# A change to a kernel

A Trainium2 kernel in raw Bass. Each change is traced through the code before it is run; then its result is given, and at the end why.

## The inputs

From the reference program:

~~~python
D_MODEL = 1024
BATCH = 1
SEQ = 256
DEPTH = 2
BRANCH_W = D_MODEL // 2
N_BRANCH = 3
SB_HDIM = 64
SB_HEADS = BRANCH_W // SB_HDIM
SB_QBLOCK = 128
MB_HDIM = 64
MB_HEADS = BRANCH_W // MB_HDIM
MB_BLOCK = 256
MB_TOPK = 3
MB_QCHUNK = 16
ROPE_THETA = 500000.0
ROPE_DIM = MB_HDIM // 4
ML_HEADS = 4
ML_HDIM = BRANCH_W // ML_HEADS
ML_CHUNK = 64
CONV_W = 4
N_GROUPS = 4
EXPERTS_PER_GROUP = 8
N_EXPERTS = N_GROUPS * EXPERTS_PER_GROUP
EXPERT_TOPK = 2
D_EXPERT = D_MODEL // 4
RMS_EPS = 1e-6
P_IN = 10 * BRANCH_W + 2 * ML_HEADS + N_BRANCH * D_MODEL
kernel_name = "hybrid_sb_moba_mlstm_hmoe"
_drawn_inputs = setup_inputs
def setup_inputs(seed: int = 0) -> dict:
    key = jax.random.key(seed)
    ks = jax.random.split(key, 20)
    def nrm(k, shape, scale):
        return jax.random.normal(k, shape, jnp.float32) * scale
    x = nrm(ks[0], (BATCH, SEQ, D_MODEL), 1.0)
    start = jax.random.randint(ks[1], (BATCH,), 0, 4096, dtype=jnp.int32)
    positions = (start[:, None] + jnp.arange(SEQ, dtype=jnp.int32)[None, :]).astype(jnp.int32)
    norm1_g = 1.0 + nrm(ks[2], (DEPTH, D_MODEL), 0.02)
    w_in = nrm(ks[3], (DEPTH, D_MODEL, P_IN), D_MODEL ** -0.5)
    qn_g = 1.0 + nrm(ks[4], (DEPTH, MB_HDIM), 0.02)
    kn_g = 1.0 + nrm(ks[5], (DEPTH, MB_HDIM), 0.02)
    conv_w = nrm(ks[6], (DEPTH, CONV_W, 2 * BRANCH_W), CONV_W ** -0.5)
    i_bias = nrm(ks[7], (DEPTH, ML_HEADS), 0.1)
    f_bias = jnp.linspace(3.0, 6.0, ML_HEADS, dtype=jnp.float32)[None, :] + nrm(ks[8], (DEPTH, ML_HEADS), 0.1)
    ml_gate_b = jnp.concatenate([i_bias, f_bias], axis=-1)
    w_branch = nrm(ks[9], (DEPTH, N_BRANCH, BRANCH_W, D_MODEL), BRANCH_W ** -0.5)
    w_out = nrm(ks[10], (DEPTH, D_MODEL, D_MODEL), D_MODEL ** -0.5)
    norm2_g = 1.0 + nrm(ks[11], (DEPTH, D_MODEL), 0.02)
    w_rg = nrm(ks[12], (DEPTH, D_MODEL, N_GROUPS), D_MODEL ** -0.5)
    b_rg = nrm(ks[13], (DEPTH, N_GROUPS), 0.01)
    w_re = nrm(ks[14], (DEPTH, D_MODEL, N_EXPERTS), D_MODEL ** -0.5)
    b_re = nrm(ks[15], (DEPTH, N_EXPERTS), 0.01)
    w1 = nrm(ks[16], (DEPTH, N_EXPERTS, D_MODEL, D_EXPERT), D_MODEL ** -0.5)
    w3 = nrm(ks[17], (DEPTH, N_EXPERTS, D_MODEL, D_EXPERT), D_MODEL ** -0.5)
    w2 = nrm(ks[18], (DEPTH, N_EXPERTS, D_EXPERT, D_MODEL), D_EXPERT ** -0.5)
    return {"x": x, "positions": positions, "norm1_g": norm1_g, "w_in": w_in,
            "qn_g": qn_g, "kn_g": kn_g, "conv_w": conv_w, "ml_gate_b": ml_gate_b,
            "w_branch": w_branch, "w_out": w_out, "norm2_g": norm2_g,
            "w_rg": w_rg, "b_rg": b_rg, "w_re": w_re, "b_re": b_re,
            "w1": w1, "w3": w3, "w2": w2}
def setup_inputs(seed=0):
    import zlib
    import numpy as np
    out = dict(_drawn_inputs(seed))
    spreads = {}
    factors = {'qn_g': 3.537, 'kn_g': 6.375, 'b_rg': 8.0, 'b_re': 6.714}
    for name, (base, spread) in spreads.items():
        noise = np.random.default_rng([zlib.crc32(name.encode()), seed]).standard_normal(out[name].shape)
        drawn = base * np.exp(spread * noise) if base else spread * noise
        out[name] = jnp.asarray(drawn.astype(out[name].dtype))
    for name, factor in factors.items():
        out[name] = (out[name] * factor).astype(out[name].dtype)
    return out
~~~

## The kernel

This version passes the check below. Parts that the changes do not touch are left out, as marked.

~~~python
from contextlib import ExitStack
import numpy as np
import concourse.bass as bass
from concourse import mybir
ALU = mybir.AluOpType
ACT = mybir.ActivationFunctionType
AX = mybir.AxisListType
F32 = mybir.dt.float32
# ... lines 9 to 14 stand in the diff
NT = SEQ // P
NK = D // P
# ... lines 17 to 20 left out
ML_HEADS = 4
# ... lines 22 to 25 left out
NEG = -1e30
NG, NE, FE = 4, 32, D // 4
NR = NG + NE
EPG = NE // NG
CHUNK = 512
# ... lines 31 to 34 left out
BATCH = 8
HALF = BATCH // 2
BATCHES = NE // BATCH
PAIRS = NE // 2
# ... lines 39 to 45 stand in the diff
EXP_LN, SILU = "natural_log_exp_and_others", "silu_and_others"
# ... lines 47 to 57 left out
def bc(ap, axis, count):
    shape = list(ap.shape)
    shape.insert(axis, count)
    return ap.unsqueeze(axis).broadcast_to(shape)
class Chain:
    def __init__(self, eng, sem):
        self.eng, self.sem, self.n = eng, sem, 0
    def mark(self, ins):
        self.n += 1
        ins.then_inc(self.sem, 1)
        return self.n
    def until(self, n):
        self.eng.wait_ge(self.sem, n)
    def after(self, ins):
        self.until(self.mark(ins))
# ... lines 73 to 87 left out
class Region:
    def __init__(self, nc, at, end):
        self.nc, self.at, self.end = nc, at, end
    def sb(self, name, shape, dt=F32):
        tile = self.nc.alloc_sbuf_tensor_at(name, shape, dt, offset=self.at)
        self.at += -(-int(np.prod(shape[1:])) * (2 if dt == BF16 else 4) // 32) * 32
        assert self.at <= self.end, (name, self.at, self.end)
        return tile
    def part(self, size):
        self.at += size
        assert self.at <= self.end, (self.at, self.end)
        return Region(self.nc, self.at - size, self.at)
    def again(self):
        return Region(self.nc, self.at, self.end)
def tensors(nc, ctx):
# ... lines 103 to 106 left out
    end = nc.sbuf_usable_end // 32 * 32
# ... lines 108 to 113 stand in the diff
    t.eps, t.junk = sb("eps", [P, 1]), sb("junk", [P, 1])
    t.fold, t.index, t.index_i = sb("fold", [P, SLOTS]), sb("index", [P, NE]), sb("index_i", [P, NE], I32)
    t.slot_no = sb("slot_no", [P, SLOTS])
    t.in_group, t.in_group_i = sb("index_in_group", [P, NE]), sb("index_in_group_i", [P, NE], I32)
# ... lines 118 to 121 left out
    t.sq = sb("sum_sq", [P, NT, 3])
    t.msum = sb("sum_sq_both", [P, NT])
    t.wr, t.br = sb("w_router", [P, NK, NR]), sb("b_router", [P, NR])
    t.tri_bf, t.ones_bf = sb("tri_strict_bf", [P, P], BF16), sb("ones_bf", [P, P], BF16)
# ... lines 126 to 128 left out
    t.ring_a = sb("weight_ring", [P, MIX_RING, UNIT])
# ... lines 130 to 132 left out
    sb = one.again().sb
# ... lines 134 to 140 left out
    sb = one_b.sb
    units_one = sb("units_over_attention", [P, 4, UNIT])
    t.act1, t.u = sb("silu_h1", [P, 2, SLOTS]), sb("h3_weighted", [P, 2, SLOTS])
# ... lines 144 to 153 stand in the diff
    r = two.again()
    t.aT = [r.sb(f"xnT_{n}", [P, NK, SEQ], F32R) for n in ("high", "low")]
# ... lines 156 to 161 left out
    once_selT = r.again().sb("unit_over_selectT", [P, UNIT])
# ... lines 163 to 165 left out
    once_XT1 = r.again().sb("unit_over_XT1", [P, UNIT])
    XT1 = r.sb("XT1", [P, NK, BATCH * SLOTS])
    t.wif, t.ifT = r.again().sb("w_if", [P, NK, SLOTS]), Region(nc, r.at + 1024, two.end).sb("if_by_feature", [P, SEQ])
    units_gate = r.sb("unit_over_gates", [P, UNIT])
# ... lines 170 to 182 stand in the diff
    t.ring_a_at, t.split_at = [10, 11, 6, 8], 12
    three = whole.again()
    t.slot_i = three.again().sb("slot_no_i", [P, SLOTS], I32)
    sb = three.again().sb
    t.ta, t.tb, t.tw = sb("attn_a", [P, 4, 384]), sb("attn_b", [P, 4, 384]), sb("attn_w", [P, 4, 384])
    t.convw, t.convr = sb("conv_w", [P, 4 * 2 * NC]), sb("conv_rows", [4 * 2 * NC, P])
    sb = spare.sb
# ... lines 190 to 198 left out
    sb = r.sb
    t.xT = three.again().sb("xT_router", [P, NK, SEQ])
    t.XT = [sb("XT0", [P, NK, BATCH * SLOTS]), XT1]
    sel_at = r.at
    t.sel, t.selw = sb("select", [P, NT, BATCH, 2, SLOTS], F32R), sb("select_weighted", [P, NT, BATCH, SLOTS])
# ... lines 204 to 207 left out
    t.ps_a = ctx.enter_context(nc.psum_tensor("ps_a", [P, 4, 512], F32))
# ... lines 209 to 214 stand in the diff
    return t
def mixer_unit(sp, t, d, l, u, sem):
    kind, c = STREAM[u // 2]
    h = u % 2
    if kind == "in":
        src = d.w_in[l].rearrange("(k p) n -> p k n", p=P)[:, 4 * h:4 * h + 4, c:c + CHUNK]
    elif kind == "branch":
# ... lines 222 to 228 stand in the diff
def setup(nc, t, d):
    E = t.expert_sems
    squared, rs_ready, ach = E("next_sum_sq"), E("next_rstd"), E("next_act_chain")
    xs_ready = E("next_x_scaled")
    constants, pos_in, x_in = t.constants, t.pos_in, t.x_in
    FILLED, NUMBERED, MASKED = 8, 11, 16
# ... lines 235 to 244 stand in the diff
        for buf, v in fills:
            nc.gpsimd.memset(buf[:, :], v).then_inc(constants, 1)
        nc.gpsimd.iota(t.index_i[:, :], pattern=[[1, NE]], base=0, channel_multiplier=0).then_inc(constants, 1)
        nc.gpsimd.iota(t.slot_i[:, :], pattern=[[1, SLOTS]], base=1, channel_multiplier=0).then_inc(constants, 1)
        nc.gpsimd.iota(t.in_group_i[:, :], pattern=[[0, NG], [1, EPG]], base=0, channel_multiplier=0).then_inc(constants, 1)
        pool.wait_ge(constants, FILLED)
        for buf, cmp, row, part, fill in [
# ... lines 252 to 255 left out
                (t.neg_mask, ALU.is_ge, -1, 1, NEG)]:
            nc.gpsimd.affine_select(out=buf[:, :], in_=buf[:, :], compare_op=cmp, fill=fill, base=0,
# ... lines 258 to 264 stand in the diff
        ch = Chain(act, ach)
        nc.scalar.preload_act_table_set(EXP_LN)
        for tt in range(NT):
            act.wait_ge(x_in[tt], 16)
            nc.scalar.activation(t.xs[:, tt, :], t.x[:, tt, :], ACT.Square,
                                 accum_out=t.msum[:, tt:tt + 1]).then_inc(squared, 1)
# ... lines 271 to 275 left out
        for tt in range(NT):
            nc.scalar.activation(t.xs[:, tt, CHUNK:], t.x[:, tt, CHUNK:], ACT.Copy,
                                 scale=t.rs[:, tt:tt + 1]).then_inc(ach, 1)
    def run_vector(dve):
# ... lines 280 to 284 left out
        for to, ints in ((t.in_group, t.in_group_i), (t.index, t.index_i), (t.slot_no, t.slot_i)):
            v.tensor_copy(to[:, :], ints[:, :])
        dve.wait_ge(rs_ready, 1)
        for tt in range(NT):
            v.tensor_scalar(t.xs[:, tt, 0:CHUNK], t.x[:, tt, 0:CHUNK], t.rs[:, tt:tt + 1], None,
                            ALU.mult).then_inc(xs_ready, 1)
        dve.wait_ge(constants, MASKED)
# ... lines 292 to 298 stand in the diff
    ch.after(v.tensor_copy(t.pos[:, :], t.pos_i[:, :]))
    ch.after(v.tensor_tensor(t.ang[:, :, :], bc(t.pos[:, :], 2, ROT), bc(t.freq[:, :], 1, NT), ALU.mult))
# ... lines 301 to 308 left out
        ch.after(v.scalar_tensor_tensor(out=t.ang[:, :, :], in0=t.turn[:, :, :], scalar=-c,
                                        in1=t.ang[:, :, :], op0=ALU.mult, op1=ALU.add))
    ch.after(v.tensor_scalar(t.turn[:, :, :], t.ang[:, :, :], np.pi / 2, -two_pi, ALU.is_gt, ALU.mult))
    ch.after(v.scalar_tensor_tensor(out=t.turn[:, :, :], in0=t.ang[:, :, :], scalar=np.pi / 2,
                                    in1=t.turn[:, :, :], op0=ALU.add, op1=ALU.add))
# ... lines 314 to 316 left out
def layer(nc, t, d, l):
    S = t.mixer_sems
    last_layer = l == DEPTH - 1
# ... lines 320 to 350 left out
    ang_ready, trig_ready = S("angles_ready"), S("trig_ready")
    dch, ach = S("dve_chain"), S("act_chain")
# ... lines 353 to 363 stand in the diff
    unit_used, y_first = S("unit_used"), S("y_first_half")
    sel_ready, selw_ready = S("select_ready"), S("weighted_ready")
# ... lines 366 to 385 stand in the diff
    banks, gathers = 0, 0
# ... lines 387 to 414 left out
    for p in range(PAIRS):
        last = p == PAIRS - 1
# ... lines 417 to 428 left out
        if last:
# ... lines 430 to 442 stand in the diff
    outputs(PAIRS - 1)
# ... lines 444 to 454 left out
    def place_of(n):
        return ONCE_UNITS.index(n) if n in ONCE_UNITS else ONCE + turn[n] % RING
    def unit_buf(n):
        return t.once[ONCE_UNITS.index(n)] if n in ONCE_UNITS else t.ring[turn[n] % RING]
    def load_unit(sp, n):
        kind, e = order[n]
        src = {"w1": d.w1, "w3": d.w3, "w2": d.w2}[kind][l, e].rearrange("(p k) n -> p (k n)", p=P)
        sp.dma_start(unit_buf(n), src).then_inc(unit_in[place_of(n)], 16)
    def arrived(eng, n):
        eng.wait_ge(unit_in[place_of(n)], 16 * (1 if n in ONCE_UNITS else turn[n] // RING + 1))
    def mixer_begins(eng, of):
        eng.wait_ge(t.mixer_cleared, of * len(t.mixer_sems.runs()))
# ... lines 467 to 475 stand in the diff
        def split_last(u):
            sp.wait_ge(lo_ready, 2 * (u + 1))
        def units_ahead(u):
# ... lines 479 to 494 left out
            elif u == MIX_UNITS - 1:
# ... lines 496 to 513 left out
                for i in range(12, RING):
                    sp.wait_ge(part_used, MIX_PARTS - SPLITS + 2 * ((i - 12) // 2 + 1))
# ... lines 516 to 521 stand in the diff
                for src, dst in [
# ... lines 523 to 560 left out
        if not last_layer:
            mixer_begins(sp, l + 1)
            load_gain1(sp, t, d, l + 1)
            for u in range(MIX_RING):
                for at in (t.ring_a_at[u], t.split_at)[:1 if u else 2]:
                    sp.wait_ge(unit_used, max(c for n, c in enumerate(used) if place_of(n) == ONCE + at))
                mixer_unit(sp, t, d, l + 1, u, t.ahead[u])
        else:
# ... lines 569 to 579 stand in the diff
# ... lines 580 to 582 left out
        pool.wait_ge(xhi, NK)
        pool.wait_ge(xn_split, NK)
# ... lines 585 to 595 left out
        if not last_layer:
            pool.wait_ge(rows_given, 4)
# ... lines 598 to 603 stand in the diff
        mm, tr = nc.tensor.matmul, nc.tensor.transpose
# ... lines 605 to 775 left out
        def branch(b, halves=(0, 1)):
# ... lines 777 to 818 left out
        def idle_work(count):
            for _ in range(count):
                mm(ps_y[:, 0, 0:P], t.ident[:, :], t.ones[:, :], start=True, stop=True)
# ... lines 822 to 824 left out
        for b in range(2):
# ... lines 826 to 829 left out
            last.then_inc(x_tr, 1)
        for q in range(2, PARTS):
            last = out_tile(q)
# ... lines 833 to 839 stand in the diff
# ... lines 840 to 843 left out
# ... lines 844 to 850 stand in the diff
# ... lines 851 to 853 left out
# ... lines 854 to 877 stand in the diff
# ... lines 878 to 895 left out
        def first_rows():
            for tt in range(NT):
# ... lines 898 to 903 stand in the diff
# ... lines 904 to 909 left out
        def hidden(e, n):
# ... lines 911 to 917 left out
            for w in range(2):
# ... lines 919 to 922 left out
                for i in range(2):
                    for c in range(TILES):
                        ins = mm(ps_h[c * SLOTS:(c + 1) * SLOTS, w * FE:(w + 1) * FE], xT[:, 2 * c + i, slots],
                                 unit[:, 2 * c + i, :], start=w == 0 and i == 0, stop=i == 1,
                                 skip_group_check=True)
                        if i == 1:
                            ins.then_inc(unit_used, 1)
        def outputs(p, n):
# ... lines 931 to 934 left out
# ... lines 935 to 940 stand in the diff
                        c = 2 * e + j
                        w2 = unit_buf(n + e)[:, j * D + n2 * 512:j * D + (n2 + 1) * 512]
                        mm(ps_y[c * SLOTS:(c + 1) * SLOTS, n2, :], t.hid[p % 2][:, e, j, :], w2, start=True,
                           stop=True, skip_group_check=True).then_inc(done, 1)
# ... lines 945 to 947 left out
        with pe.Fori(0, rounds) as r:
            for what, arg in steps:
# ... lines 950 to 953 left out
                elif what == "first":
                    bank = first_step_bank(arg)
                    if arg == 0:
# ... lines 957 to 962 stand in the diff
                    kind, k = STEPS[i]
                    if uses:
                        pe.wait_ge(taken, uses)
# ... lines 966 to 974 left out
                    last.then_inc(given, 1)
# ... lines 976 to 991 stand in the diff
                            last.then_inc(s_done, 1)
                elif what == "hT":
                    e, uses = arg
                    pe.wait_ge(h_copied, e + 1)
                    if uses:
                        pe.wait_ge(taken, uses)
# ... lines 998 to 1011 left out
    def run_scalar(act):
        ch = Chain(act, ach)
        A = nc.scalar.activation
# ... lines 1015 to 1145 left out
        for half in range(2):
            split(2)
            act.wait_ge(merged, 5 + half)
            A(aT[0][:, 4 * half:4 * half + 4, :], gates[:, NC + 4 * half:NC + 4 * half + 4, :],
              ACT.Copy).then_inc(merged_hi, 1)
        split(8)
        def rstd(tt, summed, done):
            act.wait_ge(summed, tt + 1)
# ... lines 1154 to 1163 stand in the diff
            return b.rearrange("p (k q) -> p k q", k=NK)
# ... lines 1165 to 1175 stand in the diff
            act.wait_ge(rs_ready, tt + 1)
            act.wait_ge(xg_ready[tt], parts)
# ... lines 1178 to 1198 stand in the diff
            for k in range(6):
# ... lines 1200 to 1206 left out
        with act.Fori(0, rounds) as r:
            for what, arg in steps:
# ... lines 1209 to 1238 left out
                elif what == "hT":
# ... lines 1240 to 1243 left out
                    A(t.act1[:, :, :], ps_x[:, 0:2 * SLOTS].rearrange("p (j s) -> p j s", j=2),
                      ACT.Silu).then_inc(silu_h, 1)
                elif what == "y":
                    p, n = arg
                    for n2 in range(2):
                        act.wait_ge(*((y_first, TILES * (p + 1)), (unit_used, used[n]))[n2])
                        if p:
# ... lines 1251 to 1257 stand in the diff
                first_rows()
        if not last_layer:
# ... lines 1260 to 1268 stand in the diff
            act.wait_ge(next_rs, 1)
            mixer_begins(act, l + 1)
            for tt in range(NT):
                A(xs[:, tt, CHUNK:], t.x[:, tt, CHUNK:], ACT.Copy, scale=t.rs[:, tt:tt + 1]).then_inc(next_chain, 1)
    def run_vector(dve):
        ch = Chain(dve, dch)
# ... lines 1275 to 1379 left out
        split(12)
# ... lines 1381 to 1386 stand in the diff
        for q in range(2):
            dve.wait_ge(mb_sq, q + 1)
            v.tensor_reduce(hss[:, q, :], xs[:, q, :].rearrange("p (h n) -> p h n", n=HD), AX.X,
                            ALU.add).then_inc(mb_ss, 1)
# ... lines 1391 to 1414 left out
        def merge(b, half):
# ... lines 1416 to 1422 left out
            ins = v.tensor_tensor(gb, ps, gb, ALU.mult)
            if b:
                ch.after(ins)
                ins = v.tensor_tensor(g0, g0, gb, ALU.add)
# ... lines 1427 to 1431 left out
        ch.after(v.scalar_tensor_tensor(out=ta[:, :, :], in0=psA[:, :, 0:384], scalar=float(ML_HD) ** -0.5,
                                        in1=ta[:, :, :], op0=ALU.mult, op1=ALU.mult))
# ... lines 1434 to 1464 left out
        def sum_squares(tt, squared, count, done):
            dve.wait_ge(squared, count)
            v.tensor_tensor(t.msum[:, tt:tt + 1], t.sq[:, tt, 0:1], t.sq[:, tt, 1:2], ALU.add).then_inc(done, 1)
        def low(tt):
            dve.wait_ge(xn_hi_done, tt + 1)
            v.scalar_tensor_tensor(out=t.xn_lo[tt][:, :], in0=t.xg[tt][:, :], scalar=t.rs[:, tt:tt + 1],
                                   in1=t.xn_hi[tt][:, :].bitcast(F32), op0=ALU.mult,
                                   op1=ALU.subtract).then_inc(xn_lo_done, 1)
        def logits_out(tt):
            dve.wait_ge(logits_done, tt + 1)
# ... lines 1475 to 1480 stand in the diff
        dve.wait_ge(out_parts, 1)
        add_out(0, out[1][:, 0, :], slice(CHUNK, D))
        group_x(0, slice(CHUNK, D), 2)
# ... lines 1484 to 1542 stand in the diff
            "p (t e) -> p t e", t=NT), scalar=1.0, in1=t.A[:, :, :], op0=ALU.add, op1=ALU.mult))
# ... lines 1544 to 1555 left out
        def first_rows():
            for k in (6, 7):
                dve.wait_ge(rows_given, k // 2 + 1)
                ins = v.tensor_scalar(t.XT[0][:, k, :], first_bank(k), t.g2K[:, k:k + 1], None, ALU.mult)
# ... lines 1560 to 1575 stand in the diff
        ch.after(v.tensor_tensor(t.w1[:, :, :], t.w1[:, :, :], t.ohg[:, :, :], ALU.mult))
# ... lines 1577 to 1585 left out
        with dve.Fori(0, rounds) as r:
            for what, arg in steps:
# ... lines 1588 to 1595 left out
                elif what == "hT":
# ... lines 1597 to 1610 left out
                    dve.wait_ge(hid_ready, e + 1)
                elif what == "y":
                    p, _ = arg
                    for n2 in range(2):
                        dve.wait_ge(yhi_done, 2 * p + n2 + 1)
# ... lines 1616 to 1628 stand in the diff
                dve.wait_ge(go_dve, 1)
                dve.sem_clear(go_dve)
                select(0, 0)
# ... lines 1632 to 1642 stand in the diff
            mixer_begins(dve, l + 1)
            dve.wait_ge(next_rs, 1)
            for tt in range(NT):
                v.tensor_scalar(xs[:, tt, 0:CHUNK], t.x[:, tt, 0:CHUNK], t.rs[:, tt:tt + 1], None,
                                ALU.mult).then_inc(xs_ready, 1)
    return run_sync, run_gpsimd, run_tensor, run_scalar, run_vector
def build_program(nc, d):
    with ExitStack() as ctx:
        t = tensors(nc, ctx)
        stages = [setup(nc, t, d)] + [layer(nc, t, d, l) for l in range(DEPTH)]
        with nc.Block(no_gpsimd_drain=True) as block:
            @block.sync
            def _(sp):
# ... lines 1656 to 1698 left out
~~~

## The check

Each version is built for the chip and then run in the instruction-level simulator with its race detector on. The run must end, and the outputs must be finite and agree with the reference within bounds. A version can fail by a data race, a semaphore race, a deadlock, NaN or inf, wrong values, a read of memory that it has not written, or a refusal by the build. The simulator fills memory that was never written with NaN and refuses most reads of bytes that still belong to an earlier tile.

## Change 1, to the kernel above

~~~diff
--- before.py
+++ after.py
@@ -9,6 +9,7 @@
 F32R = mybir.dt.float32r
 BF16 = mybir.dt.bfloat16
 I32 = mybir.dt.int32
+U32 = mybir.dt.uint32
 P = 128
 SEQ, D = 256, 1024
 DEPTH = 2
@@ -39,7 +40,7 @@
 UNIT = 2048
 PART = UNIT // 2
 SPLITS = 6
-ONCE_UNITS = (4, 5, 9)
+ONCE_UNITS = (4, 5, 3, 21)
 MIX_RING = 4
 PARTS = 4
 TILES = P // SLOTS
@@ -108,6 +109,7 @@
     ctx.enter_context(nc.sbuf_tensor("arena", [P, (end - base) // 4], F32))
     whole = Region(nc, base, end)
     sb = whole.sb
+    once_x = whole.again().sb("unit_over_x", [P, UNIT])
     t.x = sb("x_res", [P, NT, D])
     t.ident, t.trineg, t.tri = (sb(n, [P, P]) for n in ("ident", "trineg", "tri"))
     t.neg_mask, t.ones, t.negones = (sb(n, [P, P]) for n in ("neg_mask", "ones", "negones"))
@@ -144,10 +146,9 @@
     t.lg = sb("logits", [P, NT, NR])
     t.gmax, t.gsum, t.gkmin = (sb(n, [P, NT]) for n in ("group_max", "group_sum", "group_key_min"))
     t.gexp, t.ohg, t.keyg = (sb(n, [P, NT, NG]) for n in ("group_exp", "group_pick", "group_key"))
-    t.m1, t.m2, t.kmin, t.er, t.w1, t.w2 = (sb(n, [P, NT, NG]) for n in (
-        "first_max", "second_max", "key_min", "max_ratio", "first_w", "second_w"))
-    t.em, t.key, t.oh1, t.oh2 = (sb(n, [P, NT, NE]) for n in (
-        "expert_rest", "expert_key", "first_pick", "second_pick"))
+    t.er, t.w1, t.w2 = (sb(n, [P, NT, NG]) for n in ("max_ratio", "first_w", "second_w"))
+    t.oh1, t.oh2 = (sb(n, [P, NT, NE]) for n in ("first_pick", "second_pick"))
+    t.tops, t.top_at = sb("top_logits", [P, NT, NG, EPG]), sb("top_places", [P, NT, NG, EPG], U32)
     t.A = sb("assigned", [P, NT, NE], BF16)
     t.most = sb("most_tokens", [P, 2])
     two = whole.part(73728)
@@ -170,13 +171,12 @@
     t.xs = r.again().sb("scaled_x", [P, NT, D])
     once_y = r.again().sb("unit_over_y", [P, UNIT])
     t.yhi, t.ylo = r.sb("y_hi", [P, D], F32R), r.sb("y_lo", [P, D], F32R)
-    t.ylo_sink = Region(nc, r.at - 4 * D, two.end).sb("squares_of_last_quarter", [P, CHUNK])
     spare = r.again()
     xn_first.append(r.sb("xn_first_lo", [P, D], F32R))
     t.xn_hi, t.xn_lo = ([first, second] for first, second in zip(xn_first, xn_second))
     units_split = split_buffers.sb("units_over_splits", [P, 6, UNIT])
     one_, split_ = ([b[:, i, :] for i in range(n)] for b, n in ((units_one, 4), (units_split, 6)))
-    t.once = [once_y[:, :], once_XT1[:, :], once_selT[:, :]]
+    t.once = [once_y[:, :], once_XT1[:, :], once_selT[:, :], once_x[:, :]]
     t.ring = [one_[0], one_[2], one_[1], one_[3], units_branch[:, 0, :], units_branch[:, 1, :], t.ring_a[:, 2, :],
               units_gate[:, :], t.ring_a[:, 3, :], units_branch[:, 2, :], t.ring_a[:, 0, :], t.ring_a[:, 1, :]]
     t.ring += [split_[i] for i in (0, 3, 1, 4, 2, 5)]
@@ -209,6 +209,7 @@
     t.ps_b = ctx.enter_context(nc.psum_tensor("ps_b", [P, 4, 512], F32))
     t.mixer_sems, t.expert_sems, t.lasting_sems = (Sems(nc, ctx) for _ in range(3))
     L = t.lasting_sems
+    t.first_part = L("first_part_in")
     t.ahead, t.gain_in = [L(f"mixer_units_ahead{i}") for i in range(MIX_RING)], L("gain1_in")
     t.constants, t.pos_in, t.x_in = L("constants"), L("positions_loaded"), [L(f"x_tile{i}") for i in range(NT)]
     t.mixer_cleared, t.experts_cleared = L("mixer_sems_cleared"), L("expert_sems_cleared")
@@ -222,7 +223,12 @@
         src = d.w_branch[l, c].rearrange("(c p) n -> p c n", p=P)[:, :, h * CHUNK:(h + 1) * CHUNK]
     else:
         src = d.w_out[l].rearrange("(j p) n -> p j n", p=P)[:, 4 * h:4 * h + 4, c * CHUNK:(c + 1) * CHUNK]
-    sp.dma_start(t.ring_a[:, u % MIX_RING, :].rearrange("p (k n) -> p k n", k=4), src).then_inc(sem, 16)
+    to = t.ring_a[:, u % MIX_RING, :].rearrange("p (k n) -> p k n", k=4)
+    if u == 0:
+        sp.dma_start(to[:, 0:2, :], src[:, 0:2, :]).then_inc(t.first_part, 16)
+        sp.dma_start(to[:, 2:4, :], src[:, 2:4, :]).then_inc(sem, 16)
+    else:
+        sp.dma_start(to, src).then_inc(sem, 16)
 def load_gain1(sp, t, d, l):
     sp.dma_start(t.gain1[:, :], d.norm1_g[l].rearrange("(k p) -> p k", p=P),
                  allow_slow_non_contiguous=True).then_inc(t.gain_in, 16)
@@ -235,10 +241,11 @@
     def run_sync(sp):
         for tt in range(NT):
             sp.dma_start(t.x[:, tt, :], d.x[0, tt * P:(tt + 1) * P, :]).then_inc(x_in[tt], 16)
+        mixer_unit(sp, t, d, 0, 0, t.ahead[0])
+        load_gain1(sp, t, d, 0)
+        for u in range(1, MIX_RING):
+            mixer_unit(sp, t, d, 0, u, t.ahead[u])
         sp.dma_start(t.pos_i[:, :], d.positions[0].rearrange("(t p) -> p t", p=P), allow_slow_non_contiguous=True).then_inc(pos_in, 16)
-        load_gain1(sp, t, d, 0)
-        for u in range(MIX_RING):
-            mixer_unit(sp, t, d, 0, u, t.ahead[u])
     def run_gpsimd(pool):
         fills = [(t.ones, 1.0), (t.eps, EPS), (t.ident, 0.0), (t.trineg, -1.0), (t.tri, 1.0), (t.tri_strict, 1.0),
                  (t.neg_mask, 0.0), (t.negones, -1.0)]
@@ -258,7 +265,7 @@
                                     pattern=[[row, P]], channel_multiplier=part).then_inc(constants, 1)
     def run_tensor(pe):
         pe.wait_ge(constants, 1)
-        for _ in range(10):
+        for _ in range(16):
             nc.tensor.matmul(t.ps_a[:, 0, 0:P], t.ones[:, :], t.ones[:, :], start=True, stop=True)
         pe.wait_ge(constants, MASKED)
     def run_scalar(act):
@@ -292,7 +299,6 @@
         v.tensor_copy(t.tri_bf[:, :], t.tri_strict[:, :])
         v.tensor_copy(t.ones_bf[:, :], t.ones[:, :])
         v.tensor_reduce(t.fold[:, :], t.ident[:, :].rearrange("p (c s) -> p s c", c=TILES), AX.X, ALU.add)
-        dve.wait_ge(pos_in, 16)
     return run_sync, run_gpsimd, run_tensor, run_scalar, run_vector
 def angles(nc, dve, t, chain):
     ch, v = chain, nc.vector
@@ -353,11 +359,10 @@
     router_in, wr_ready = S("router_loads"), S("router_scaled")
     out_parts, if_T = S("out_parts"), S("if_T_copied")
     xg_ready = [S("x_grouped_first"), S("x_grouped_second")]
-    x_tr, xT_first, xT_second = S("x_transposed"), S("xT_first_half"), S("xT_second_half")
+    x_tr, xT_act, xT_dve = S("x_transposed"), S("xT_by_scalar"), S("xT_by_vector")
     sq_done, msum_ready, rs_ready = S("sum_sq_done"), S("sum_sq_both"), S("rstd_ready")
-    xT_third, xT_last = S("xT_third_quarter"), S("xT_last_quarter")
-    logits_done, gexp_in, gexp_done, er_in, er_done, picked, counted = (S(n) for n in (
-        "logits_done", "group_exp_in", "group_exp_done", "ratio_in", "ratio_done", "picked", "counted"))
+    logits_done, exps_in, exps_done, picked, counted = (S(n) for n in (
+        "logits_done", "exps_in", "exps_done", "picked", "counted"))
     S = t.expert_sems
     xn_hi_done, xn_lo_done, rounds_ready = S("xn_high_done"), S("xn_low_done"), S("rounds_ready")
     unit_in = [S(f"unit_in{i}") for i in range(len(t.once) + len(t.ring))]
@@ -366,20 +371,21 @@
     rows_given, rows_act, rows_dve = S("first_rows_given"), S("first_rows_act"), S("first_rows_dve")
     first_given, first_taken, given, taken = S("first_given"), S("first_taken"), S("bank_given"), S("bank_taken")
     h_copied, silu_h, hid_ready = S("h_copied"), S("silu_h_done"), S("hid_ready")
-    yhi_done, ylo_done, s_done, s_last, x_added = (S(n) for n in (
-        "y_high_done", "y_low_done", "scattered", "last_scattered", "x_added"))
+    yhi_done, ylo_done, s_done, s_last, x_out = (S(n) for n in (
+        "y_high_done", "y_low_done", "scattered", "last_scattered", "x_out"))
+    x_in_sums, counts_read = S("x_in_sums"), S("counts_read")
     esq_done, esum_ready, next_rs = S("next_sum_sq"), S("next_sum_sq_both"), S("next_rstd")
     xs_ready, next_chain = S("next_x_scaled"), S("next_act_chain")
     round_over, stored = S("round_over"), S("stored")
     round_chain, again_chain = S("round_dve_chain"), S("again_dve_chain")
     go_pe, go_act, go_dve = S("go_on_pe"), S("go_on_act"), S("go_on_dve")
     of_a_round = [unit_used, y_first, sel_ready, selw_ready, rows_given, rows_act, rows_dve, first_given, first_taken,
-                  given, taken, h_copied, silu_h, hid_ready, yhi_done, ylo_done, s_done, s_last, x_added, round_over,
+                  given, taken, h_copied, silu_h, hid_ready, yhi_done, ylo_done, s_done, s_last, round_over,
                   round_chain, again_chain, *unit_in]
     psP, psA = t.ps_a, t.ps_b
     ps_h, ps_x, ps_y = t.ps_b[:, 0, :], t.ps_b[:, 1, :], t.ps_b[:, 2:4, :]
     logits = [psA[:, tt, 0:NR] for tt in range(NT)]
-    counts = psP[:, 3, :]
+    counts, most_of = psA[:, 3, :], psA[:, 2, 0:NE]
     SMALLS = 8
     ROUTER = 6
     order, used, steps = [], [], []
@@ -430,13 +436,13 @@
             outputs(p - 1)
         if p == 0:
             steps.extend((("first", 1), ("first", 2)))
-        elif p == 1:
-            steps.append(("first_selT", 0))
         if p:
             gather()
             if not last:
                 steps.append(("scatter", p - 1))
         hidden_T(2 * p + 1)
+        if p == 0:
+            steps.append(("first_selT", 0))
         if last:
             steps.append(("scatter", p - 1))
         select_next()
@@ -467,9 +473,9 @@
     def experts_begin(eng):
         eng.wait_ge(t.experts_cleared, (l + 1) * len(t.expert_sems.runs()))
     def first_step_bank(i):
-        return psP[:, (0, 1, 3)[i], :]
+        return psA[:, (2, 3, 2)[i], :]
     def first_bank(k):
-        return psP[:, k // 2, k % 2 * 256:(k % 2 + 1) * 256]
+        return psA[:, k // 2, k % 2 * 256:(k % 2 + 1) * 256]
     def run_sync(sp):
         def after_branch(b):
             sp.wait_ge(part_used, PARTS * (FIRST_BRANCH + b + 1))
@@ -516,6 +522,11 @@
                     if i == RING - 2:
                         load_unit(sp, ONCE_UNITS[2])
                     load_unit(sp, ring_units[i])
+                sp.wait_ge(x_in_sums, 1)
+                sp.wait_ge(xg_ready[0], 2)
+                sp.wait_ge(xg_ready[1], 3)
+                sp.wait_ge(sq_done, 5)
+                load_unit(sp, ONCE_UNITS[3])
         for u in range(MIX_RING, MIX_UNITS):
             if u == MIX_RING + 2:
                 sp.wait_ge(begun, 2)
@@ -569,11 +580,11 @@
             for n in range(2):
                 for tt in range(NT):
                     c = slice(n * CHUNK, (n + 1) * CHUNK)
-                    sp.wait_ge(x_added, 2 * n + tt + 1)
+                    sp.wait_ge(x_out, 2 * n + tt + 1)
                     sp.dma_start(d.out[0, tt * P:(tt + 1) * P, c], t.x[:, tt, c]).then_inc(stored, 16)
             sp.wait_ge(stored, 64)
     def run_gpsimd(pool):
-        pool.wait_ge(t.ahead[0], 16 * (l + 1))
+        pool.wait_ge(t.first_part, 16 * (l + 1))
         nc.gpsimd.tensor_copy(mix_buf(whi, 0), mix_raw(0)).then_inc(begun, 1)
         if l:
             pool.wait_ge(xs_ready, NT)
@@ -598,6 +609,7 @@
             pool.wait_ge(rows_act, 3)
             pool.wait_ge(selw_ready, NT)
             pool.wait_ge(unit_in[PLACES - 1], 16)
+            pool.wait_ge(unit_in[place_of(ONCE_UNITS[3])], 16)
             for run in t.mixer_sems.runs():
                 nc.gpsimd.sem_clear(run).then_inc(t.mixer_cleared, 1)
     def run_tensor(pe):
@@ -833,7 +845,7 @@
         last.then_inc(out_parts, 1)
         third_quarter(0)
         last_quarter(0).then_inc(part_used, 1)
-        pe.wait_ge(xT_first, 2)
+        pe.wait_ge(xT_act, 2)
         pe.wait_ge(wr_ready, 1)
         for tt in range(NT):
             for k in range(4):
@@ -844,7 +856,7 @@
         transposed(psA[:, 2, :], 0, 4, 4)
         third_quarter(2)
         last_quarter(2).then_inc(part_used, 1)
-        pe.wait_ge(xT_second, 1)
+        pe.wait_ge(xT_dve, 1)
         for k in range(4, NK):
             last = router(k, 0)
         last.then_inc(logits_done, 1)
@@ -854,24 +866,27 @@
         transposed(psA[:, 3, :], 1, 4, 2)
         pe.wait_ge(xm_added, 4)
         transposed(psA[:, 2, :], 1, 6, 2)
-        pe.wait_ge(xT_third, 1)
+        pe.wait_ge(xT_act, 3)
         for k in (4, 5):
             router(k, 1)
-        pe.wait_ge(xT_last, 1)
+        pe.wait_ge(xT_dve, 2)
         for k in (6, 7):
             last = router(k, 1)
         last.then_inc(logits_done, 1)
-        idle_work(12)
+        def x_to_sums(tt, n2):
+            return mm(psP[:, 2 * tt + n2, :], t.ident[:, :], t.x[:, tt, n2 * CHUNK:(n2 + 1) * CHUNK], start=True,
+                      stop=False, skip_group_check=True)
         experts_begin(pe)
+        x_to_sums(0, 0); x_to_sums(0, 1); x_to_sums(1, 0)
         pe.wait_ge(picked, 1)
         mm(counts[:, 0:2 * NE], t.tri_bf[:, :], t.A[:, :, :].rearrange("p t e -> p (t e)"), start=True, stop=True,
            skip_group_check=True)
         mm(counts[:, NE:2 * NE], t.ones_bf[:, :], t.A[:, 0, :], start=False, stop=True,
            skip_group_check=True).then_inc(counted, 1)
         for tt in range(NT):
-            last = mm(ps_x[:, 0:NE], t.ones_bf[:, :], t.A[:, tt, :], start=tt == 0, stop=tt == NT - 1)
+            last = mm(most_of, t.ones_bf[:, :], t.A[:, tt, :], start=tt == 0, stop=tt == NT - 1)
         last.then_inc(counted, 1)
-        idle_work(2)
+        x_to_sums(1, 1).then_inc(x_in_sums, 1)
         def rows(bank, q):
             for i in range(2):
                 k = 2 * q + i
@@ -898,6 +913,8 @@
                 pe.wait_ge(sel_ready, tt + 1)
                 pe.wait_ge(xn_hi_done, tt + 1)
                 for k in range(NK):
+                    if tt == 0 and k == NK // 2:
+                        pe.wait_ge(counts_read, 1)
                     features = slice(k * P, (k + 1) * P)
                     mm(first_bank(k), t.xn_hi[tt][:, features], t.sel[:, tt, :, 0, :], start=tt == 0 and k % 2 == 0,
                        stop=False, skip_group_check=True)
@@ -935,6 +952,8 @@
             pe.wait_ge(hid_ready, 2 * p + 2)
             if p:
                 pe.wait_ge(ylo_done, 2 * p)
+            else:
+                pe.wait_ge(first_taken, 3)
             for n2, done in enumerate((y_first, unit_used)):
                 for e in range(2):
                     for j in range(2):
@@ -957,6 +976,7 @@
                         pe.wait_ge(selw_ready, NT)
                     else:
                         pe.wait_ge(sel_ready, 2 * NT)
+                        pe.wait_ge(first_taken, 1)
                     (select_T(bank, arg - 1) if arg else slot_weights(bank)).then_inc(first_given, 1)
                 elif what == "gather":
                     n, i, uses = arg
@@ -976,16 +996,14 @@
                 elif what == "scatter":
                     p = arg
                     for n2 in range(2):
-                        if p == 0:
-                            pe.wait_ge(first_taken, 2 + n2)
                         pe.wait_ge(yhi_done, 2 * p + n2 + 1)
                         pe.wait_ge(ylo_done, 2 * p + n2 + 1)
                         for tt in range(NT):
                             for y in (t.yhi, t.ylo):
                                 last = mm(psP[:, 2 * tt + n2, :],
                                           t.selT[p // HALF % 2][:, p % HALF, tt * P:(tt + 1) * P],
-                                          y[:, n2 * 512:(n2 + 1) * 512], start=p == 0 and y is t.yhi,
-                                          stop=p == PAIRS - 1 and y is t.ylo)
+                                          y[:, n2 * 512:(n2 + 1) * 512], start=False,
+                                          stop=p == PAIRS - 1 and y is t.ylo, skip_group_check=True)
                             if p == PAIRS - 1:
                                 last.then_inc(s_last, 1)
                         if p < PAIRS - 1:
@@ -1154,10 +1172,10 @@
             r = t.rs[:, tt:tt + 1]
             ch.after(A(r, t.msum[:, tt:tt + 1], ACT.Ln, bias=t.eps[:, :], scale=1.0 / D))
             A(r, r, ACT.Exp, scale=-0.5).then_inc(done, 1)
-        def square(tt, cols, i, done, before):
+        def square(tt, of, count, i, done, before):
             if before:
                 act.wait_ge(done, before)
-            A(t.selw[:, :, :, :].rearrange("p t e s -> p (t e s)")[:, 0:cols.stop - cols.start], t.x[:, tt, cols],
+            A(t.selw[:, :, :, :].rearrange("p t e s -> p (t e s)")[:, 0:count], of,
               ACT.Square, accum_out=t.sq[:, tt, i:i + 1]).then_inc(done, 1)
         halves = [slice(n * CHUNK, (n + 1) * CHUNK) for n in range(2)]
         def grouped(b):
@@ -1165,11 +1183,11 @@
         act.wait_ge(merged_lo, 2)
         act.wait_ge(xm_added, 1)
         for tt in range(NT):
-            square(tt, halves[0], 0, sq_done, tt)
+            square(tt, t.x[:, tt, halves[0]], CHUNK, 0, sq_done, tt)
         for b in range(2):
             act.wait_ge(x_tr, b + 1)
             A(t.xT[:, 2 * b:2 * b + 2, :], psA[:, b, :].rearrange("p (k n) -> p k n", k=2),
-              ACT.Copy).then_inc(xT_first, 1)
+              ACT.Copy).then_inc(xT_act, 1)
         A(grouped(t.xg[1][:, :])[:, :, 0:P // 2], t.x[:, 1, 0:CHUNK].rearrange("p (q k) -> p k q", k=NK),
           ACT.Copy).then_inc(xg_ready[1], 1)
         def x_normalised(tt, parts):
@@ -1178,21 +1196,21 @@
             A(t.xn_hi[tt][:, :], t.xg[tt][:, :], ACT.Copy, scale=t.rs[:, tt:tt + 1]).then_inc(xn_hi_done, 1)
         experts_begin(act)
         act.wait_ge(xm_added, 2)
-        square(0, halves[1], 1, sq_done, 2)
+        square(0, t.x[:, 0, halves[1]], CHUNK, 1, sq_done, 2)
         rstd(0, msum_ready, rs_ready)
         x_normalised(0, 2)
         act.wait_ge(xm_added, 3)
-        square(1, slice(CHUNK, CHUNK + 256), 1, sq_done, 3)
+        square(1, t.x[:, 1, CHUNK:CHUNK + 256], 256, 1, sq_done, 3)
         act.wait_ge(x_tr, 4)
-        A(t.xT[:, 4:6, P:], psA[:, 3, 0:256].rearrange("p (k n) -> p k n", k=2), ACT.Copy).then_inc(xT_third, 1)
+        A(t.xT[:, 4:6, P:], psA[:, 3, 0:256].rearrange("p (k n) -> p k n", k=2), ACT.Copy).then_inc(xT_act, 1)
         act.wait_ge(xm_added, 4)
-        square(1, slice(CHUNK + 256, D), 2, sq_done, 4)
+        square(1, t.x[:, 1, CHUNK + 256:], 256, 2, sq_done, 4)
         rstd(1, msum_ready, rs_ready)
         x_normalised(1, 3)
-        act.wait_ge(gexp_in, 1)
-        A(t.gexp[:, :, :], t.gexp[:, :, :], ACT.Exp).then_inc(gexp_done, 1)
-        act.wait_ge(er_in, 1)
-        A(t.er[:, :, :], t.er[:, :, :], ACT.Exp).then_inc(er_done, 1)
+        act.wait_ge(exps_in, 1)
+        A(t.gexp[:, :, :], t.gexp[:, :, :], ACT.Exp).then_inc(exps_done, 1)
+        act.wait_ge(exps_in, 2)
+        A(t.er[:, :, :], t.er[:, :, :], ACT.Exp).then_inc(exps_done, 1)
         nc.scalar.preload_act_table_set(SILU)
         act.wait_ge(router_in, 16 * ROUTER)
         def first_rows():
@@ -1251,7 +1269,7 @@
                             act.wait_ge(s_done, 2 * (p - 1) + n2 + 1)
                         A(t.yhi[:, n2 * 512:(n2 + 1) * 512], ps_y[:, n2, :], ACT.Copy).then_inc(yhi_done, 1)
             with act.If(r + 1 < rounds):
-                act.wait_ge(x_added, 4)
+                act.wait_ge(s_last, 4)
                 act.sem_inc(round_over, 1)
                 act.wait_ge(go_act, 1)
                 act.sem_clear(go_act)
@@ -1260,9 +1278,9 @@
             nc.scalar.preload_act_table_set(EXP_LN)
             for n in range(2):
                 for tt in range(NT):
-                    act.wait_ge(x_added, 2 * n + tt + 1)
+                    act.wait_ge(x_out, 2 * n + tt + 1)
                     if n + tt < 2:
-                        square(tt, halves[n], n, esq_done, 2 * n + tt)
+                        square(tt, t.x[:, tt, halves[n]], CHUNK, n, esq_done, 2 * n + tt)
             act.wait_ge(esum_ready, NT)
             Chain(act, next_chain).after(A(t.rs[:, :], t.msum[:, :], ACT.Ln, bias=t.eps[:, :], scale=1.0 / D))
             A(t.rs[:, :], t.rs[:, :], ACT.Exp, scale=-0.5).then_inc(next_rs, 1)
@@ -1381,6 +1399,7 @@
         sb_softplus(0); if_bias(); split(4)
         split(1); conv(0); log_f(); split(3)
         if l == 0:
+            dve.wait_ge(t.pos_in, 16)
             angles(nc, dve, t, ch).then_inc(ang_ready, 1)
         out_low(0, 0, sb_e); split(4)
         sb_softplus(1); split(1); conv(1); split(3)
@@ -1475,6 +1494,16 @@
             dve.wait_ge(rs_ready, tt + 1)
             return ch.mark(v.scalar_tensor_tensor(out=t.lg[:, tt, :], in0=logits[tt], scalar=t.rs[:, tt:tt + 1],
                                                   in1=t.br[:, :], op0=ALU.mult, op1=ALU.add))
+        four = "p t (g e) -> p t g e"
+        groups, rest = t.lg[:, :, 0:NG], t.lg[:, :, NG:].rearrange(four, g=NG)
+        def tops(tt):
+            for g in range(NG):
+                last = v.max(t.tops[:, tt, g, :], rest[:, tt, g, :])
+            return ch.mark(last)
+        def top_places(tt):
+            for g in range(NG):
+                last = v.max_index(t.top_at[:, tt, g, :], t.tops[:, tt, g, :], rest[:, tt, g, :])
+            return ch.mark(last)
         third, last = slice(CHUNK, CHUNK + 256), slice(CHUNK + 256, D)
         group_x(0, slice(0, CHUNK), 1)
         experts_begin(dve)
@@ -1484,59 +1513,46 @@
         sum_squares(0, sq_done, 3, msum_ready)
         low(0)
         dve.wait_ge(x_tr, 3)
-        v.tensor_copy(t.xT[:, 4:, 0:P], psA[:, 2, :].rearrange("p (k n) -> p k n", k=4)).then_inc(xT_second, 1)
+        v.tensor_copy(t.xT[:, 4:, 0:P], psA[:, 2, :].rearrange("p (k n) -> p k n", k=4)).then_inc(xT_dve, 1)
+        ch.until(logits_out(0))
+        first_tops = tops(0)
         dve.wait_ge(out_parts, 2)
         add_out(1, out[1][:, 1, 0:256], third)
         group_x(1, third, 3)
         dve.wait_ge(part_used, MIX_PARTS)
         add_out(1, psP[:, 3, 0:256], last)
         group_x(1, last, 4)
-        logits_out(0)
         dve.wait_ge(x_tr, 5)
-        v.tensor_copy(t.xT[:, 6:, P:], psA[:, 2, 0:256].rearrange("p (k n) -> p k n", k=2)).then_inc(xT_last, 1)
+        v.tensor_copy(t.xT[:, 6:, P:], psA[:, 2, 0:256].rearrange("p (k n) -> p k n", k=2)).then_inc(xT_dve, 1)
         dve.wait_ge(sq_done, 5)
         v.scalar_tensor_tensor(out=t.msum[:, 1:2], in0=t.sq[:, 1, 0:1], scalar=t.sq[:, 1, 1:2], in1=t.sq[:, 1, 2:3],
                                op0=ALU.add, op1=ALU.add).then_inc(msum_ready, 1)
+        ch.until(first_tops)
+        top_places(0)
         ch.until(logits_out(1))
-        four = "p t (g e) -> p t g e"
-        groups, rest = t.lg[:, :, 0:NG], t.lg[:, :, NG:].rearrange(four, g=NG)
-        em, key, oh1, oh2, A = (b[:, :, :].rearrange(four, g=NG) for b in (t.em, t.key, t.oh1, t.oh2, t.A))
-        place_in_group = bc(t.in_group[:, :], 1, NT)
-        n = ch.mark(v.tensor_reduce(t.m1[:, :, :], rest, AX.X, ALU.max))
+        oh1, oh2, A = (b[:, :, :].rearrange(four, g=NG) for b in (t.oh1, t.oh2, t.A))
         g = ch.mark(v.tensor_reduce(t.gmax[:, :], groups, AX.X, ALU.max))
-        ch.until(n)
-        n = ch.mark(v.tensor_tensor(key, rest, bc(t.m1[:, :, :], 3, EPG), ALU.is_equal))
+        ch.until(tops(1))
+        n = top_places(1)
         ch.until(g)
         g = ch.mark(v.tensor_tensor(t.keyg[:, :, :], groups, bc(t.gmax[:, :], 2, NG), ALU.is_equal))
         ch.until(n)
-        n = ch.mark(v.scalar_tensor_tensor(out=t.key[:, :, :], in0=t.key[:, :, :], scalar=-64.0,
-                                           in1=place_in_group, op0=ALU.mult, op1=ALU.add))
+        in_group = t.in_group[:, :].rearrange("p (g e) -> p g e", g=NG)
+        for i, oh in enumerate((oh1, oh2)):
+            for tt in range(NT):
+                n = ch.mark(v.tensor_tensor(oh[:, tt], in_group, bc(t.top_at[:, tt, :, i], 2, EPG), ALU.is_equal))
         ch.until(g)
         g = ch.mark(v.scalar_tensor_tensor(out=t.keyg[:, :, :], in0=t.keyg[:, :, :], scalar=-64.0,
                                            in1=bc(t.index[:, 0:NG], 1, NT), op0=ALU.mult, op1=ALU.add))
         ch.until(n)
-        n = ch.mark(v.tensor_reduce(t.kmin[:, :, :], key, AX.X, ALU.min))
+        n = ch.mark(v.tensor_tensor(A, oh1, oh2, ALU.add))
         ch.until(g)
-        g = ch.mark(v.tensor_reduce(t.gkmin[:, :], t.keyg[:, :, :], AX.X, ALU.min))
+        ch.after(v.tensor_reduce(t.gkmin[:, :], t.keyg[:, :, :], AX.X, ALU.min))
+        ch.after(v.tensor_tensor(t.ohg[:, :, :], t.keyg[:, :, :], bc(t.gkmin[:, :], 2, NG), ALU.is_equal))
         ch.until(n)
-        n = ch.mark(v.tensor_tensor(oh1, key, bc(t.kmin[:, :, :], 3, EPG), ALU.is_equal))
-        ch.until(g)
-        g = ch.mark(v.tensor_tensor(t.ohg[:, :, :], t.keyg[:, :, :], bc(t.gkmin[:, :], 2, NG), ALU.is_equal))
-        ch.until(n)
-        n = ch.mark(v.scalar_tensor_tensor(out=t.em[:, :, :], in0=t.oh1[:, :, :], scalar=NEG,
-                                           in1=t.lg[:, :, NG:], op0=ALU.mult, op1=ALU.add))
-        v.tensor_tensor(t.gexp[:, :, :], groups, bc(t.gmax[:, :], 2, NG), ALU.subtract).then_inc(gexp_in, 1)
-        ch.until(n)
-        ch.after(v.tensor_reduce(t.m2[:, :, :], em, AX.X, ALU.max))
-        n = ch.mark(v.tensor_tensor(key, em, bc(t.m2[:, :, :], 3, EPG), ALU.is_equal))
-        v.tensor_tensor(t.er[:, :, :], t.m2[:, :, :], t.m1[:, :, :], ALU.subtract).then_inc(er_in, 1)
-        ch.until(n)
-        ch.after(v.scalar_tensor_tensor(out=t.key[:, :, :], in0=t.key[:, :, :], scalar=-64.0,
-                                           in1=place_in_group, op0=ALU.mult, op1=ALU.add))
-        ch.after(v.tensor_reduce(t.kmin[:, :, :], key, AX.X, ALU.min))
-        ch.after(v.tensor_tensor(oh2, key, bc(t.kmin[:, :, :], 3, EPG), ALU.is_equal))
-        ch.after(v.tensor_tensor(A, oh1, oh2, ALU.add))
         v.tensor_tensor(A, A, bc(t.ohg[:, :, :], 3, EPG), ALU.mult).then_inc(picked, 1)
+        v.tensor_tensor(t.gexp[:, :, :], groups, bc(t.gmax[:, :], 2, NG), ALU.subtract).then_inc(exps_in, 1)
+        v.tensor_tensor(t.er[:, :, :], t.tops[:, :, :, 1], t.tops[:, :, :, 0], ALU.subtract).then_inc(exps_in, 1)
         dve.wait_ge(picked, 1)
         dve.wait_ge(counted, 1)
         ch.after(v.scalar_tensor_tensor(out=t.place[:, :, :], in0=counts[:, 0:2 * NE].rearrange(
@@ -1560,16 +1576,17 @@
                 if k % 2:
                     ins.then_inc(rows_dve, 1)
         select(0, 0)
+        dve.wait_ge(counted, 2)
+        v.tensor_reduce(t.most[:, 0:1], most_of, AX.X, ALU.max).then_inc(counts_read, 1)
         low(1)
         big = float(1.5 * 2 ** 23)
-        dve.wait_ge(counted, 2)
-        ch.after(v.tensor_reduce(t.most[:, 0:1], ps_x[:, 0:NE], AX.X, ALU.max))
+        dve.wait_ge(counts_read, 1)
         ch.after(v.tensor_scalar(t.most[:, 1:2], t.most[:, 0:1], SLOTS / 2 - 0.5, 1.0 / SLOTS, ALU.add, ALU.mult))
         ch.after(v.tensor_scalar(t.most[:, 1:2], t.most[:, 1:2], big, -big, ALU.add, ALU.add))
         v.tensor_copy(t.rounds[:, :], t.most[0:1, 1:2]).then_inc(rounds_ready, 1)
-        dve.wait_ge(gexp_done, 1)
+        dve.wait_ge(exps_done, 1)
         ch.after(v.tensor_reduce(t.gsum[:, :], t.gexp[:, :, :], AX.X, ALU.add))
-        dve.wait_ge(er_done, 1)
+        dve.wait_ge(exps_done, 2)
         ch.after(v.tensor_scalar(t.w1[:, :, :], t.er[:, :, :], 1.0, None, ALU.add))
         ch.after(v.tensor_tensor(t.w1[:, :, :], t.w1[:, :, :], bc(t.gsum[:, :], 2, NG), ALU.mult))
         ch.after(v.reciprocal(t.w1[:, :, :], t.w1[:, :, :]))
@@ -1616,13 +1633,6 @@
                         c = slice(n2 * 512, (n2 + 1) * 512)
                         v.tensor_tensor(t.ylo[:, c], ps_y[:, n2, :], t.yhi[:, c].bitcast(F32),
                                         ALU.subtract).then_inc(ylo_done, 1)
-            for n in range(2):
-                for tt in range(NT):
-                    dve.wait_ge(s_last, 2 * n + tt + 1)
-                    c = slice(n * CHUNK, (n + 1) * CHUNK)
-                    v.tensor_tensor(t.x[:, tt, c], psP[:, 2 * tt + n, :], t.x[:, tt, c],
-                                    ALU.add).then_inc(x_added, 1)
-            dve.wait_ge(x_added, 4)
             rch.until(rch.n)
             with dve.If(r + 1 < rounds):
                 dve.sem_inc(round_over, 1)
@@ -1632,11 +1642,18 @@
                 select(0, 1)
                 first_rows()
                 weigh(0, Chain(dve, again_chain))
+        def sums_to_x(tt, n):
+            dve.wait_ge(s_last, 2 * n + tt + 1)
+            v.tensor_copy(t.x[:, tt, n * CHUNK:(n + 1) * CHUNK], psP[:, 2 * tt + n, :]).then_inc(x_out, 1)
+        for n in range(2):
+            for tt in range(NT):
+                sums_to_x(tt, n)
         if not last_layer:
             last = Chain(dve, again_chain)
             last.n = 1
+            dve.wait_ge(x_out, 4)
             last.after(v.scalar_tensor_tensor(
-                out=t.ylo_sink[:, :], in0=t.x[:, 1, CHUNK:], scalar=1.0, in1=t.x[:, 1, CHUNK:], op0=ALU.mult,
+                out=t.h[:, :], in0=t.x[:, 1, CHUNK:], scalar=1.0, in1=t.x[:, 1, CHUNK:], op0=ALU.mult,
                 op1=ALU.mult, accum_out=t.sq[:, 1, 1:2]))
             sum_squares(0, esq_done, 3, esum_ready)
             sum_squares(1, esq_done, 3, esum_ready)
~~~

### Trace

**1. The hunks, in order.**
- `U32`; `ONCE_UNITS = (4, 5, 3, 21)`.
- `once_x`, an alias at the start of `whole`, over `t.x`; added to `t.once`.
- Router buffers: `tops`, `top_at` (U32) replace m1/m2/kmin/em/key; `ylo_sink` removed.
- `first_part`: unit 0 is loaded as two DMAs; gpsimd waits on the first.
- Setup: load order changes, 16 warm-up matmuls, the `pos_in` wait moves to before `angles`.
- Semaphores renamed or merged: `xT_act`, `xT_dve`, `exps_in`, `exps_done`, `x_out`; new `x_in_sums`, `counts_read`.
- `counts` = psA bank 3, `most_of` = psA bank 2; `first_step_bank` = psA (2, 3, 2); `first_bank` = psA 0..3; `first_selT` moves into p == 0.
- SP loads unit 21 over x after four waits; Pool waits for it before clearing the mixer semaphores.
- PE: `x_to_sums` seeds psP; scatter uses `start=False`; new waits `counts_read`, `first_taken` 1 and 3.
- ACT: new `square` signature; round end waits `s_last`.
- DVE: `max`/`max_index` routing, earlier read of `most_of`, `sums_to_x` after the loop, sink `t.h`.

**2. Alias size.** `t.x` is [P, 2, 1024] fp32 = 8192 bytes; `once_x` is [P, 2048] fp32 = 8192 bytes, same offset. No SBUF growth. `tops` plus `top_at` take 512 bytes; `em` and `key` freed 512 and m1/m2/kmin 96.

**3. Does the load of unit 21 overtake a reader of x?** Readers and their covers:
- `x_to_sums`: `x_in_sums` sits on the last matmul. The Trainium skill, PSUM — Partial Sum Buffer, states that matmuls complete in program order, so all four are covered. The transposes of x are matmuls issued earlier.
- ACT squares: five increments of `sq_done`, waited at 5.
- Grouped copies: `x_normalised(0, 2)` and `(1, 3)` give the totals 2 and 3, which SP waits for.
- `add_out` writes: each `group_x` with a count of 2..4 stands beside the matching `add_out`; the body is left out.

The printed readers are all covered.

**4. Unit 21 overwritten or reloaded too early?** `sums_to_x` waits `s_last`, on the last scatter matmuls, which follow every matmul reading unit 21. Reloading of once units for a second round lies in left-out lines. `place_of(21)` = 3 and `unit_in` has `len(t.once) + len(t.ring)` entries, so the index is consistent provided `ONCE` follows the tuple's length; its definition is left out.

**5. Split of unit 0.** Parts are `PART` = 1024 elements, i.e. k 0:2 and 2:4. Pool's `mix_raw(0)` is the first part and waits `first_part` ≥ 16(l+1); one DMA per layer increments it. The second DMA keeps `t.ahead[0]` at 16 per layer, so waits on it still cover k 2:4. Whether any other reader takes k 0:2 on `ahead[0]` alone is in left-out lines.

**6. `pos_in`.** The first reader, `tensor_copy(t.pos, t.pos_i)`, is in `angles`, directly behind the moved wait. `t.pos_in` is a lasting semaphore, not cleared.

**7. Merged semaphores.** `xT_act`: 1, 2 from the loop; 3 only after `x_tr` 4, which PE issues after its wait for 2. `xT_dve`: 2 needs `x_tr` 5, issued after PE's wait for 1. Neither wait can be met by another increment. `exps_in`: two DVE instructions back to back, ACT waits 1 then 2; one engine increments, and the skill gives the VectorE and ScalarE queues as strict FIFO. `exps_done` has the same shape on ACT.

**8. Can `x_to_sums` write a psP bank still being read?** The last reader of psP bank 3 is `add_out(1, psP[:, 3, 0:256], last)`. PE has waited `xm_added` 4 before `transposed(psA[:, 2, :], 1, 6, 2)`, so all four additions have finished and x is final. Each seed is 512 fp32, one whole bank, with `start=True`: all bits are set and the scatter accumulates onto x. `idle_work` is removed, and `counts` and the first banks left psP. With several rounds the sum simply continues.

**9. `counts` and `most_of` banks.** Bank 3 was last read by ACT's xT copy (`xT_act` 3, waited by PE). Bank 2 was last read by DVE (`xT_dve` 2). `counts`: the first matmul writes 64 columns with start, the second accumulates on 32:64. DVE reads bank 3 after `counted` 1 while PE writes bank 2: different banks.

**10. `first_rows` into psA 0..3.** k = 0..3 write banks 0, 1, which held the logits. DVE's `logits_out(1)` is closed by `ch.until` before `picked`. k = 4 writes bank 2 after `counts_read`. k = 6 writes bank 3: the `counts` read is under `ch.after`, before `select(0, 0)` raises `sel_ready`. In later rounds `counts_read` stays 1, since it is not in `of_a_round`.

**11. First steps against readers of rows.** Step 0 writes bank 2 (rows k = 4, 5, read by ACT); step 1 writes bank 3 (k = 6, 7, read by DVE). `selw_ready` comes from `weigh`, after DVE's `first_rows` in program order. The wait on `rows_act` would stand in `hidden` or line 956's neighbourhood, left out; `hidden` reads XT[0], and where step 0 stands against it is left out. Step 2 reuses bank 2 after `first_taken` ≥ 1. `outputs(0)` writes banks 2, 3 after `first_taken` 3; `first_selT` now follows `hidden_T(1)` in p == 0, before `outputs(0)` at p == 1, so 3 is reachable in step order. The removed scatter wait guarded psP banks no longer shared, and the scatter's read of `t.selT[0]`, which the wait for `first_taken` 3 in `outputs(0)` now covers.

**12. `max`/`max_index`.** `EPG` = 8, so input and output are 8 wide, both in SBUF. `tops(0)` follows `ch.until(logits_out(0))`; `top_places` follows `ch.until(first_tops)` or `ch.until(tops(1))`. `logits_done` 1 needs only `xT_dve` 1, already issued, so the earlier `logits_out(0)` cannot block. The U32 broadcast operand of `is_equal` is converted to fp32, exact for 0..7. `er` = second − first matches m2 − m1. Ties have negligible probability.

**13. DVE chain.** `ch.until(n)` covers both `top_places` and then the four one-hots. `gexp` reads `gmax` after `until(g)`. `t.most[:, 0:1]` is reread after `counts_read`. `ohg` is under `ch.after`.

**14. Tail.** `s_last` belongs to the round and holds 4 after the final round. The copies read bank 2tt+n after its last matmul; PE is then on another bank. The square waits `x_out` 4. `t.h` is written as a [P, 512] sink: its declaration is left out; its last readers are PE's hT transposes, finished before `s_last`. `x_out` is never cleared per round and counts 4 once. ACT's round end waits `s_last` 4 before `round_over`, so the clear follows the last increments.

**15. Weighing.** No printed line yields a certain fault. The riskiest new access is the DMA of unit 21 over `t.x`, closed by `x_in_sums`, `xg_ready` 2 and 3, `sq_done` 5. The remaining risks, in order: a race on psA bank 2 or on the first part of unit 0, then the shape of `t.h`, all resting on left-out lines. The forecast is a pass.

Verdict before the run: it passes the check (chance of passing: 66 in 100).

### Result

The version passed the check. It also gave the right result on a Trainium2 chip.

## Why change 1 passed

A near version failed with a data race:

~~~text
PsumBankConflict: PSUM bank conflict (core 0): DVE READ(ps_b) and the earlier PE WRITE(ps_b) both use PSUM bank 7, partitions 0-31, and nothing orders them: the earlier instruction is PE instruction #1955 and engine DVE is only synchronized with PE instructions through #1953.
Prior Instruction I-3262 :  PE Matmult out=[dt.float32@ps_b_set+1600:[[2048, 128], [1, 32]]] in=[dt.bfloat16@assigned_112_set+32:[[64, 128], [1, 32]], dt.bfloat16@ones_bf_81_set:[[128, 128], [1, 128]]] start_tensor_calc=False stop_tensor_calc=True tile_size=(128, 128) tile_position=(0, 0)  update:S[counted]++1
[cut]
~~~

From that version to this one (the hunks that bear on the fault; 3 others are left out):

~~~diff
--- before.py
+++ after.py
@@ -386,5 +386,5 @@
     ps_h, ps_x, ps_y = t.ps_b[:, 0, :], t.ps_b[:, 1, :], t.ps_b[:, 2:4, :]
     logits = [psA[:, tt, 0:NR] for tt in range(NT)]
-    counts = psA[:, 3, :]
+    counts, most_of = psA[:, 3, :], psA[:, 2, 0:NE]
     SMALLS = 8
     ROUTER = 6
@@ -885,5 +885,5 @@
            skip_group_check=True).then_inc(counted, 1)
         for tt in range(NT):
-            last = mm(counts[:, 2 * NE:3 * NE], t.ones_bf[:, :], t.A[:, tt, :], start=tt == 0, stop=tt == NT - 1)
+            last = mm(most_of, t.ones_bf[:, :], t.A[:, tt, :], start=tt == 0, stop=tt == NT - 1)
         last.then_inc(counted, 1)
         x_to_sums(1, 1).then_inc(x_in_sums, 1)
@@ -914,5 +914,5 @@
                 pe.wait_ge(xn_hi_done, tt + 1)
                 for k in range(NK):
-                    if tt == 0 and k == NK - 2:
+                    if tt == 0 and k == NK // 2:
                         pe.wait_ge(counts_read, 1)
                     features = slice(k * P, (k + 1) * P)
@@ -1577,5 +1578,5 @@
         select(0, 0)
         dve.wait_ge(counted, 2)
-        v.tensor_reduce(t.most[:, 0:1], counts[:, 2 * NE:3 * NE], AX.X, ALU.max).then_inc(counts_read, 1)
+        v.tensor_reduce(t.most[:, 0:1], most_of, AX.X, ALU.max).then_inc(counts_read, 1)
         low(1)
         big = float(1.5 * 2 ** 23)
~~~

The tightest place is the window after `dve.wait_ge(counted, 1)`. DVE then reads `counts[:, 0:2 * NE]` in `psA[:, 3, :]` while PE may still be running the two matmuls that raise `counted` to 2. The Trainium skill, PSUM — Partial Sum Buffer, gives the rule: two engines on one bank and quadrant collide even at disjoint columns, so the guard is by bank. `most_of = psA[:, 2, 0:NE]` puts those two matmuls in another bank.

The near version wrote them to `counts[:, 2 * NE:3 * NE]`. The message names I-3262 with output `ps_b_set+1600`, which is 3 × 512 + 64, 32 columns wide, input `assigned_112_set+32` (tt = 1), updating `counted`. It is PE #1955, and DVE was synchronized only through #1953, the first `counted` increment. The DVE instruction is cut from the message; it is likely the `scalar_tensor_tensor` into `t.place`. The earlier kernel was protected the same way: `counts` in `psP[:, 3, :]`, totals in `ps_x`.

The move makes bank 2 shared with `first_bank(4)`. DVE reads `most_of` after `counted` 2, and `pe.wait_ge(counts_read, 1)` at `k == NK // 2` = 4 holds PE's write until then. No run is shown of a version with the new bank and the wait left at k = 6.

The trace in hindsight. Step 9 decided it, "DVE reads bank 3 after `counted` 1 while PE writes bank 2"; step 10 closed the reuse at k = 4. Step 15 did not rank this window first.

Step 12 is false in "`logits_done` 1 needs only `xT_dve` 1": PE also waits `xT_act` 2 and `wr_ready` 1 before it. Step 8 is inexact in "`idle_work` is removed": the diff removes the calls `idle_work(12)` and `idle_work(2)`, the definition stays, and it writes `ps_y[:, 0, 0:P]` in `ps_b`, not psP.

Resting on left-out lines: step 3 (`group_x`), 4 (`ONCE`, reloads), 5 (`mix_raw(0)`), 8 (`add_out` raising `xm_added`), 10 (`select`), 11 (`rows_act`; "`outputs(0)` at p == 1", as the printed `outputs(p - 1)` stands under `if last:`), 14 (readers of `t.h`). The pass settles, for this run, the doubts on bank 2, unit 0's first part and `t.h`.

To carry over. When small matmul outputs are moved between PSUM banks, check for each ScalarE or VectorE read that its wait covers every matmul writing that bank, not only those writing its columns. Then check that the first later matmul into the new bank waits for that read.
